# A change to a kernel

A Trainium2 kernel in raw Bass. Each change is traced through the code before it is run; then its result is given, and at the end why.

## The inputs

From the reference program:

~~~python
D_MODEL = 1024
BATCH = 1
SEQ = 256
DEPTH = 2
N_A_LAYERS = DEPTH // 2
N_B_LAYERS = DEPTH - N_A_LAYERS
HEAD_DIM = 64
N_HEADS_A = D_MODEL // HEAD_DIM
WIDTH_A = N_HEADS_A * HEAD_DIM
DECAY_LORA = 64
ICLR_LORA = 64
N_HEADS_B = D_MODEL // HEAD_DIM
WIDTH_B = N_HEADS_B * HEAD_DIM
MOBA_BLOCK = 256
MOBA_TOPK = 3
QUERY_CHUNK = 16
ROPE_THETA = 500000.0
ROPE_DIM = HEAD_DIM // 4
RMS_EPS = 1e-6
GN_EPS = 64e-5
NEG = -1e30
DEPTH_2 = 1
N_META = 16
EPS = 1e-6
BLOCK = 128
D_RNN = D_MODEL
RG_BLOCKS = 8
RG_BS = D_RNN // RG_BLOCKS
CONV_W = 4
RG_C = 8.0
MLA_HEADS = 16
Q_LORA = 384
KV_LORA = 256
QK_NOPE = 64
QK_ROPE = 32
V_DIM = 64
ROPE_BASE = 10000.0
PEER_HEADS = 8
PEER_NKEYS = 128
PEER_EXPERTS = PEER_NKEYS * PEER_NKEYS
PEER_QDIM = 256
PEER_TOPK = 16
IN_SIZES = (D_RNN, D_RNN, Q_LORA, KV_LORA, QK_ROPE, D_MODEL, D_MODEL)
IN_SPLITS = tuple(int(s) for s in np.cumsum(IN_SIZES)[:-1])
D_IN = int(sum(IN_SIZES))
_drawn_inputs = setup_inputs
def setup_inputs(seed=0):
    out = dict(first_inputs(seed))
    for name, value in second_inputs(seed + 1).items():
        if name != "x":
            out[name + "_2"] = value
    return out
def setup_inputs(seed=0):
    import zlib
    import numpy as np
    out = dict(_drawn_inputs(seed))
    spreads = {}
    factors = {'gn_w_a': 3.192,
     'gn_b_a': 3.029,
     'norm_kv': 5.745,
     'k_norm': 6.43,
     'norm_b': 5.958,
     'q_norm_b': 8.0,
     'norm1_g_2': 15.472,
     'rg_ba_2': 64.0,
     'rg_bx_2': 64.0,
     'q_norm_g_2': 34.015,
     'kv_norm_g_2': 41.901,
     'norm2_g_2': 121.979,
     'final_g_2': 183.979,
     'conv_b_2': 8.0}
    for name, (base, spread) in spreads.items():
        noise = np.random.default_rng([zlib.crc32(name.encode()), seed]).standard_normal(out[name].shape)
        drawn = base * np.exp(spread * noise) if base else spread * noise
        out[name] = jnp.asarray(drawn.astype(out[name].dtype))
    for name, factor in factors.items():
        out[name] = (out[name] * factor).astype(out[name].dtype)
    return out
~~~

## The kernel

This version passes the check below. Parts that the changes do not touch are left out, as marked.

~~~python
from contextlib import ExitStack
import numpy as np
import concourse.bass as bass
from concourse import mybir
F32 = mybir.dt.float32
U32 = mybir.dt.uint32
ALU = mybir.AluOpType
ACT = mybir.ActivationFunctionType
AX = mybir.AxisListType
P = 128
D = 1024
KT = D // P
T = 256
NM = 16
S = NM + T
TT = T // P
H = 16
HD = 64
LORA = 64
RMS_EPS = 1e-6
GN_EPS = 64e-5
QL, KVL, ROPE = 384, 256, 32
QT, CT = QL // P, KVL // P
HP = 8
NK = 128
TOPK = 16
MLA_SCALE = float((64 + 32) ** -0.5)
MOBA_SCALE = float(HD ** -0.5)
NEG = -1e30
# ... lines 30 to 35 stand in the diff
    for name in ("k", "v", "r", "g"):
        out += [((name, half, kp), SLOT) for half in range(2) for kp in range(KT // 2)]
        if name == "k":
# ... lines 39 to 50 left out
    out += [(("gr", m), SLOT) for m in range(KT)]
    for m in range(KT):
        out += [(("rnn", m), SLOT), (("gx", m), SLOT)]
# ... lines 54 to 63 stand in the diff
    ("level", 6 * HD), ("level_t", 6 * HD), ("cos_b", T), ("sin_b", T), ("mask_b", 2 * T),
]
CONST_AT, _at = {}, 0
# ... lines 67 to 83 left out
def constants():
    c = np.zeros((P, CONST_N), np.float32)
    def put(name, a):
        at, width = CONST_AT[name]
# ... lines 88 to 125 left out
    row = i % ROPE
    cos, sin = np.cos(ang).T[row % 16], np.sin(ang).T[row % 16] * np.where(row < 16, -1.0, 1.0)[:, None]
    first = (i // ROPE % 2 == 0)[:, None]
# ... lines 129 to 135 left out
def pack_weights(w):
# ... lines 137 to 143 left out
    def tiles(m):
        return m.reshape(-1, P, m.shape[1]).transpose(1, 0, 2).reshape(P, -1)
# ... lines 146 to 155 left out
    wide = {
# ... lines 157 to 166 left out
    for key, width in weight_slots() + first_queries():
# ... lines 168 to 176 left out
        elif key[0] in wide:
# ... lines 178 to 182 left out
class Signal:
    def __init__(self, handle):
        self.handle, self.count = handle, 0
    def up(self):
        self.count += 1
        return self.handle, 1
    def dma(self):
        self.count += 16
        return self.handle, 16
class Core:
    def __init__(self, nc, ctx):
        self.nc, self.ctx = nc, ctx
        self.arena_width = 16 * 2048
        self.arena = self.sbuf("arena", self.arena_width)
        self.ring_flat = self.sbuf("ring", RING * SLOT)
        self.ring = [self.ring_flat[:, i * SLOT:(i + 1) * SLOT] for i in range(RING)]
        self.banks = [ctx.enter_context(nc.psum_tensor(f"bank{i}", [P, 512], F32)) for i in range(8)]
        self.bank_full = [Signal(self.sem(f"bank{i}_full")) for i in range(8)]
        self.bank_free = [Signal(self.sem(f"bank{i}_free")) for i in range(8)]
        self.slot_loaded = [self.sem(f"slot{i}_loaded") for i in range(RING)]
# ... lines 203 to 206 left out
        self.slots = weight_slots()
# ... lines 208 to 210 left out
    def sem(self, name):
        return self.ctx.enter_context(self.nc.semaphore(name))
    def counted(self, name):
        return Signal(self.sem(name))
    def sbuf(self, name, width):
        return self.ctx.enter_context(self.nc.sbuf_tensor(name, [P, width], F32))
    def claim(self, pe, key, b=None):
        if b is None:
            b = self.next_bank
            self.next_bank = (b + 1) % 8
        n = self.bank_full[b].count
        if n:
            pe.wait_ge(self.bank_free[b].handle, n)
        self.bank_at[key] = (b, n + 1)
        self.bank_full[b].count += 1
        return self.banks[b]
    def full(self, key):
        return self.bank_full[self.bank_at[key][0]].handle, 1
    def filled(self, eng, key):
        b, n = self.bank_at[key]
        eng.wait_ge(self.bank_full[b].handle, n)
        return self.banks[b]
    def free(self, key):
        return self.bank_free[self.bank_at[key][0]].handle, 1
    def copied(self, eng, key):
        b, n = self.bank_at[key]
        eng.wait_ge(self.bank_free[b].handle, n)
    def weights(self, pe, key):
        n = self.slot_no[key]
        pe.wait_ge(self.slot_loaded[n % RING], 16 * (n // RING + 1))
        return self.ring[n % RING]
    def used_by(self, key, bank_key):
        b, n = self.bank_at[bank_key]
        self.slot_freed[self.slot_no[key]] = (self.bank_full[b].handle, n)
    def used_now(self, key):
        handle, one = self.weights_used.up()
        self.slot_freed[self.slot_no[key]] = (handle, self.weights_used.count)
        return handle, one
    def load_weights(self, sp, stream, upto):
        while self.slots_issued < min(upto, len(self.slots)):
# ... lines 251 to 253 left out
            width = self.slots[n][1]
            at = P * sum(w for _, w in self.slots[:n])
            src = stream[at:at + P * width].rearrange("(p w) -> p w", p=P)
# ... lines 257 to 262 left out
def tiles(ap, width):
    return ap.rearrange("p (n w) -> p n w", w=width)
# ... lines 265 to 267 left out
    def part(name, a=0, b=None):
        at, w = CONST_AT[name]
# ... lines 270 to 273 left out
        at = VEC_AT[name][0] + n
# ... lines 275 to 277 left out
    claim, full, filled, free, copied, link = core.claim, core.full, core.filled, core.free, core.copied, core.link
    cst, vec, rows, small = cst_of(g), vec_of(g), g.rows, g.small
# ... lines 280 to 283 left out
    K, V, R, G, SIG, A, KK, tmp = (unit[6 + i] for i in range(8))
# ... lines 285 to 297 left out
    rstd, state = g.wide[:, 0:T], tiles(g.wide, P)
    carry = small[:, 0:KT]
    key_norm, bonus, mean, inv_dev = (small[:, 32 * i:32 * i + 32] for i in range(1, 5))
# ... lines 301 to 307 left out
    def sig(name):
        return core.counted("a_" + name)
    tree_sum = sig("tree_sum")
    squared, rms_ready, mixed, low_ready, ones_set = sig("squared"), sig("rms"), sig("mixed"), sig("low"), sig("ones")
# ... lines 312 to 320 left out
        bank = claim(pe, "ss_a")
# ... lines 322 to 345 left out
        slot = core.weights(pe, "lora")
# ... lines 347 to 375 left out
        bank = claim(pe, "carry")
# ... lines 377 to 390 left out
                        mm = nc.tensor.transpose(bank[:, i * P:(i + 1) * P], tok(src, t)[:, j * P:(j + 1) * P], cst("ident"))
# ... lines 392 to 537 left out
                    mm = nc.tensor.transpose(bank[:, i * P:(i + 1) * P], tok(A, t)[:, j * P:(j + 1) * P], cst("ident"))
# ... lines 539 to 571 left out
        bank = filled(act, "ss_a")
# ... lines 573 to 580 left out
        bank = filled(act, ("lora", "w"))
        nc.scalar.activation(tw["w"][0:LORA, :], bank[0:LORA, 0:T], ACT.Tanh).then_inc(*free(("lora", "w")))
        bank = filled(act, ("lora", "a"))
# ... lines 584 to 606 left out
        bank = filled(act, "carry")
        nc.scalar.activation(carry, bank[:, 0:KT], ACT.Exp).then_inc(*free("carry"))
        for half in range(2):
# ... lines 610 to 693 left out
        def lk(ins):
            link(dve, "dve", ins)
# ... lines 696 to 743 left out
        lk(nc.vector.scalar_tensor_tensor(out=K, in0=tmp, scalar=1.0, in1=K, op0=ALU.add, op1=ALU.mult))
# ... lines 745 to 761 left out
        for half in range(2):
# ... lines 763 to 936 left out
        first = 2 * P
# ... lines 938 to 945 left out
def moba(nc, core, g, block):
    claim, full, filled, free, copied, link = core.claim, core.full, core.filled, core.free, core.copied, core.link
    cst, vec = cst_of(g), vec_of(g)
    unit = [core.arena[:, 2048 * i:2048 * (i + 1)] for i in range(16)]
    x = tiles(g.res, S)[:, :, NM:]
    rstd = g.rstd_b
# ... lines 952 to 960 left out
    def sig(name):
        return core.counted("b_" + name)
# ... lines 963 to 1008 left out
        bank = claim(pe, ("ss_b", 1))
# ... lines 1010 to 1023 left out
        for half in range(2):
# ... lines 1025 to 1059 left out
        def scores(j):
            banks = [claim(pe, ("s_b", 2 * j + p), p) for p in range(2)]
            qT, kT = ([tiles(rotated[name], T)[p * HD:(p + 1) * HD, j, :] for p in range(2)] for name in ("qb", "kb"))
            for p in range(2):
                nc.tensor.matmul(banks[p][:, 0:P], qT[p][:, 0:P], kT[p][:, 0:P], start=True, stop=True)
            for p in range(2):
                nc.tensor.matmul(banks[p][:, P:W3], qT[p][:, P:T], kT[p], start=True, stop=True).then_inc(*full(("s_b", 2 * j + p)))
        def turn(h):
            pe.wait_ge(probs.handle, h + 1)
            key = ("pt_b", h)
            bank = claim(pe, key, 3 + h % 2)
            for i in range(3):
                mm = nc.tensor.transpose(bank[:, i * P:(i + 1) * P], SC[:, h * W3 + i * P:h * W3 + (i + 1) * P], cst("ident"))
            mm.then_inc(*full(key))
        def weigh(h):
            copied(pe, ("pt_b", h))
            key = ("o_b", h // 4)
            if h % 4 == 0:
                claim(pe, key, 6 + h // 4 % 2)
            bank = core.banks[core.bank_at[key][0]]
            pt = PT[:, h * W3:(h + 1) * W3]
            out = [bank[:, (4 * t + h % 4) * HD:(4 * t + h % 4 + 1) * HD] for t in range(2)]
            v = [V[:, t * D + h * HD:t * D + (h + 1) * HD] for t in range(2)]
            nc.tensor.matmul(out[0], pt[:, 0:P], v[0], start=True, stop=True)
            nc.tensor.matmul(out[1], pt[:, P:2 * P], v[0], start=True, stop=False)
            mm = nc.tensor.matmul(out[1], pt[:, 2 * P:W3], v[1], start=False, stop=True)
            if h % 4 == 3:
                mm.then_inc(*full(key))
        parts = iter(range(16))
# ... lines 1089 to 1110 left out
                    mm = nc.tensor.transpose(bank[:, i * P:(i + 1) * P], O[:, t * D + j * P:t * D + (j + 1) * P], cst("ident"))
# ... lines 1112 to 1136 left out
    def _(act):
        bank = filled(act, ("ss_b", 1))
# ... lines 1139 to 1143 left out
        def root(name, p):
            bank = filled(act, (name, "sum", p))
            nc.scalar.activation(pair(sq[name], p), bank[:, :], ACT.Sqrt, bias=g.eps[:, 0:1], scale=1.0 / HD)\
              .then_inc(*free((name, "sum", p)))
# ... lines 1148 to 1155 left out
        for half in range(2):
# ... lines 1157 to 1163 left out
        def exps(h):
            act.wait_ge(masked.handle, h + 1)
            for t in range(2):
                at = slice(h * W3, h * W3 + P) if t == 0 else slice(h * W3 + P, (h + 1) * W3)
                n = 2 * h + t
                ins = nc.scalar.activation(SC[:, at], SC[:, at], ACT.Exp, bias=row_max[:, n:n + 1], scale=MOBA_SCALE,
                                           accum_out=den[:, n:n + 1])
# ... lines 1171 to 1182 left out
        first = NM + P
# ... lines 1184 to 1195 left out
    def _(dve):
        def lk(ins):
            link(dve, "dve", ins)
# ... lines 1199 to 1206 left out
        def scale(name, p):
# ... lines 1208 to 1211 left out
        def turn(name, p):
            bank = filled(dve, (name, "rot", p))
            cos, sin = (cst(n).unsqueeze(1).to_broadcast([P, 2, T]) for n in ("cos_b", "sin_b"))
            dve.wait_ge(scaled[name].handle, p + 1)
            nc.vector.tensor_tensor(tiles(pair(scratch, p), T), tiles(pair(raw[name], p), T), cos, ALU.mult)
            lk(nc.vector.tensor_tensor(tiles(pair(rotated[name], p), T), tiles(bank[:, :], T), sin, ALU.mult))
            nc.vector.tensor_tensor(pair(rotated[name], p), pair(rotated[name], p), pair(scratch, p), ALU.add)\
              .then_inc(*rotated_up.up())
            dve.wait_ge(rotated_up.handle, rotated_up.count)
            dve.sem_inc(*free((name, "rot", p)))
# ... lines 1222 to 1232 left out
        def mask(h):
            bank = filled(dve, ("s_b", h))
            for t in range(2):
                at = slice(0, P) if t == 0 else slice(P, W3)
                width = P * (t + 1)
                ins = nc.vector.tensor_tensor_reduce(
                    out=SC[:, h * W3 + at.start:h * W3 + at.stop], in0=bank[:, at], in1=cst("mask_b", t * T, t * T + width),
                    scale=1.0, scalar=-3e38, op0=ALU.add, op1=ALU.max, accum_out=row_max[:, 2 * h + t:2 * h + t + 1])
# ... lines 1241 to 1247 left out
        def divide(n):
            bank = filled(dve, ("o_b", n))
            dve.wait_ge(probs.handle, 4 * n + 4)
            part = den[:, 8 * n:8 * n + 8]
# ... lines 1252 to 1282 left out
        first = NM + P
        def norm_first(j):
            nc.vector.scalar_tensor_tensor(out=g.second_in[:, j, 0:first], in0=tiles(g.res, S)[:, j, 0:first], scalar=vec("norm1", j),
                                           in1=g.rstd_c[:, 0:first], op0=ALU.mult, op1=ALU.mult).then_inc(*g.normed_c.up())
# ... lines 1287 to 1312 left out
    def _(sp):
        core.load_weights(sp, g.stream, core.slot_no[("out_b", KT - 1)] + 1 + RING)
def second_mix(nc, core, g, block):
    claim, full, filled, free, copied, link = core.claim, core.full, core.filled, core.free, core.copied, core.link
    cst, vec = cst_of(g), vec_of(g)
    taken = [0]
    def carve(width):
        taken[0] += width
        return core.arena[:, taken[0] - width:taken[0]]
# ... lines 1322 to 1327 left out
    XR = tiles(XRP, S + 4)
    CQ, CKV = tiles(carve(QT * T), T), tiles(carve(CT * S), S)
    K2, Q2 = tiles(carve(H * S), S), tiles(carve(H * T), T)
    VT, VM = carve(TT * D), carve(D)
# ... lines 1332 to 1349 left out
    rstd, q_dev, kv_dev = g.rstd_c, g.wide[:, S:S + T], g.wide[:, S + T:2 * S + T]
# ... lines 1351 to 1353 left out
    def sig(name):
        return core.counted("c_" + name)
    rgw_loaded, lam_exp, lam_in, decay_ready = (sig(n) for n in ("rgw_loaded", "lam_exp", "lam_in", "decay"))
    q_squared, kv_squared, q_normed, kv_normed = sig("q_squared"), sig("kv_squared"), sig("q_normed"), sig("kv_normed")
    padded, convolved, gated, log_decay, tanh_done, one_less, roots, rnn_ready = (
        sig(n) for n in ("padded", "convolved", "gated", "log_decay", "tanh", "one_less", "roots", "rnn"))
    kr_ready, k_ready, q_ready = sig("kr"), sig("k"), sig("q")
    masked, probs, o_ready = sig("masked"), sig("probs"), sig("o")
    FILL = list(range(12)) + [13, 15, 17, 18]
# ... lines 1363 to 1368 stand in the diff
            if bank is None:
                bank = claim(pe, (name, m))
            slot = core.weights(pe, (name, m))
# ... lines 1372 to 1376 left out
        def first_panel(m, t):
            slot = core.weights(pe, ("cq", m))
# ... lines 1379 to 1387 left out
        bank = claim(pe, ("ss_c", 1))
# ... lines 1389 to 1401 left out
        bank = claim(pe, "ss_q")
# ... lines 1403 to 1406 left out
        bank = claim(pe, "ss_kv")
# ... lines 1408 to 1417 left out
        parts = ((0, NM), (NM, P), (NM + P, P))
        for half in range(2):
            slot = core.weights(pe, ("vm", half))
# ... lines 1421 to 1437 left out
        for m in range(KT):
            bank = claim(pe, ("q2", m))
            panel("q2", m, CQ, QT, T, bank=bank)
            panel("q2", m, CQ, QT, T, first=T, bank=bank, at=QT * P).then_inc(*full(("q2", m)))
# ... lines 1442 to 1445 left out
        def scores(h):
            key = ("s_c", h)
            bank = claim(pe, key, h % 2)
            at = 0
            for t in range(TT):
                mm = nc.tensor.matmul(bank[:, at:at + KEYS[t]], Q2[:, h, t * P:(t + 1) * P], K2[:, h, 0:KEYS[t]],
                                      start=True, stop=True)
                at += KEYS[t]
            mm.then_inc(*full(key))
        def turn(h):
            pe.wait_ge(probs.handle, h + 1)
            p = SC[:, h * SW:(h + 1) * SW]
            key = ("pt_c", h)
            bank = claim(pe, key, 3 + h % 2)
            for i, at in enumerate((NM, KEYS[0] + NM, KEYS[0] + NM + P)):
                mm = nc.tensor.transpose(bank[:, i * P:(i + 1) * P], p[:, at:at + P], cst("ident"))
            mm.then_inc(*full(key))
            key = ("pm_c", h // 2)
            if h % 2 == 0:
                claim(pe, key, 5)
            bank = core.banks[core.bank_at[key][0]]
            for t, at in enumerate((0, KEYS[0])):
                mm = nc.tensor.transpose(bank[0:NM, (h % 2) * T + t * P:(h % 2) * T + (t + 1) * P], p[:, at:at + NM], cst("ident"))
            if h % 2:
                mm.then_inc(*full(key))
        def weigh(h):
            copied(pe, ("pt_c", h))
            key = ("o_c", h // 4)
            if h % 4 == 0:
                claim(pe, key, 6 + h // 4 % 2)
            bank = core.banks[core.bank_at[key][0]]
            def out(h, t):
                return bank[:, (4 * t + h % 4) * HD:(4 * t + h % 4 + 1) * HD]
            pt = PT[:, h * 3 * P:(h + 1) * 3 * P]
            v = [VT[:, t * D + h * HD:t * D + (h + 1) * HD] for t in range(2)]
            nc.tensor.matmul(out(h, 0), pt[:, 0:P], v[0], start=h % 4 == 0, stop=False)
            nc.tensor.matmul(out(h, 1), pt[:, P:2 * P], v[0], start=False, stop=False)
            nc.tensor.matmul(out(h, 1), pt[:, 2 * P:3 * P], v[1], start=False, stop=False)
            if h % 4 == 3:
                for i in range(h - 3, h + 1):
                    copied(pe, ("pm_c", i // 2))
                    pm, vm = PM[:, i % 8 * T:(i % 8 + 1) * T], VM[0:NM, i * HD:(i + 1) * HD]
                    nc.tensor.matmul(out(i, 0), pm[:, 0:P], vm, start=False, stop=False)
                    mm = nc.tensor.matmul(out(i, 1), pm[:, P:T], vm, start=False, stop=i == h)
                mm.then_inc(*full(key))
        def fill(n):
            m = n // 2
            key = ("rnn", m)
            if n % 2 == 0:
                panel("gx", m, tokens, KT, T, first=T, bank=claim(pe, key, 2)).then_inc(*core.used_now(("gx", m)))
            else:
                pe.wait_ge(rnn_ready.handle, 1)
                panel("rnn", m, tiles(GR, T), KT, T, bank=core.banks[2]).then_inc(*full(key))
# ... lines 1499 to 1516 left out
        panel("ga", 0, tokens, KT, T, first=T, bank=claim(pe, ("att", 0))).then_inc(*core.used_now(("ga", 0)))
# ... lines 1518 to 1524 left out
                    mm = nc.tensor.transpose(bank[:, i * P:(i + 1) * P], O[t][:, j * P:(j + 1) * P], cst("ident"))
                mm.then_inc(*full(key))
        copied(pe, ("turn", "o_c", TT - 1, 1))
        panel("att", 0, OT, KT, T, bank=core.banks[core.bank_at["att", 0][0]]).then_inc(*full(("att", 0)))
        core.used_by(("att", 0), ("att", 0))
        for m in range(1, KT):
# ... lines 1531 to 1533 left out
            panel("ga", m, tokens, KT, T, first=T, bank=bank).then_inc(*full(key))
            core.used_by(("ga", m), key)
        pe.wait_ge(mixed_ready.handle, KT)
# ... lines 1537 to 1540 left out
    def _(act):
        bank = filled(act, ("ss_c", 1))
# ... lines 1543 to 1555 left out
        bank = filled(act, "ss_q")
        nc.scalar.activation(q_dev, bank[:, 0:T], ACT.Sqrt, bias=g.eps[:, 0:1], scale=1.0 / QL).then_inc(*free("ss_q"))
        bank = filled(act, "ss_kv")
# ... lines 1559 to 1566 left out
        for half in range(2):
# ... lines 1568 to 1586 left out
        nc.scalar.activation(AA, AA, ACT.Sqrt, scale=-1.0).then_inc(*roots.up())
# ... lines 1588 to 1590 left out
        def exps(h):
            act.wait_ge(masked.handle, h + 1)
            at = h * SW
            for t in range(TT):
                n = 2 * h + t
                ins = nc.scalar.activation(SC[:, at:at + KEYS[t]], SC[:, at:at + KEYS[t]], ACT.Exp, bias=row_max[:, n:n + 1],
                                           scale=MLA_SCALE, accum_out=den[:, n:n + 1])
# ... lines 1598 to 1623 left out
    def _(dve):
        def lk(ins):
            link(dve, "dve", ins)
        copied(dve, ("ss_c", 1))
        lk(nc.vector.reciprocal(rstd[:, NM + P:S], rstd[:, NM + P:S]))
        for j in range(KT):
            nc.vector.scalar_tensor_tensor(out=N1[:, j, NM + P:S], in0=x[:, j, P:T], scalar=vec("norm1", j),
                                           in1=rstd[:, NM + P:S], op0=ALU.mult, op1=ALU.mult).then_inc(*g.normed_c.up())
        lk(nc.vector.tensor_scalar(lam_t[1], lam, -1.0, None, ALU.mult))
        nc.vector.tensor_tensor(lam_t[0], lam, lam_t[1], ALU.max).then_inc(*lam_in.up())
        banks = [filled(dve, ("kr", m)) for m in range(2)]
        lk(nc.vector.tensor_tensor(AA[:, 0:S], banks[1][:, 0:S], cst("rope_w"), ALU.mult))
        dve.sem_inc(*free(("kr", 1)))
        nc.vector.tensor_tensor(KR, banks[0][:, 0:S], cst("rope_m"), ALU.mult).then_inc(*free(("kr", 0)))
# ... lines 1638 to 1654 left out
        for part in range(2):
            copied(dve, ("xr", 4 * part + 3))
            for k in range(4):
                for j in range(4 * part, 4 * part + 4):
                    w, src = vec("conv_w", k * KT + j), XR[:, j, k:k + S]
# ... lines 1660 to 1709 left out
        def mask(h):
            bank = filled(dve, ("s_c", h))
            at = 0
            for t in range(TT):
                ins = nc.vector.tensor_tensor_reduce(
                    out=SC[:, h * SW + at:h * SW + at + KEYS[t]], in0=bank[:, at:at + KEYS[t]],
                    in1=cst("mask_m", t * S, t * S + KEYS[t]), scale=1.0, scalar=-3e38, op0=ALU.add, op1=ALU.max,
                    accum_out=row_max[:, 2 * h + t:2 * h + t + 1])
# ... lines 1718 to 1722 left out
        def divide(n):
            bank = filled(dve, ("o_c", n))
            part = den[:, 8 * n:8 * n + 8]
# ... lines 1726 to 1749 left out
        for m in range(KT):
# ... lines 1751 to 1756 left out
            nc.vector.tensor_tensor(Y[:, at], share[m], ST[:, at], ALU.add).then_inc(*mixed_ready.up())
        for m in range(KT):
# ... lines 1759 to 1762 left out
            nc.vector.tensor_scalar(g.n2[:, m, 0:P], x[:, m, 0:P], vec("norm2", m), None, ALU.mult).then_inc(*g.gained.up())
    @block.gpsimd
    def _(pool):
# ... lines 1766 to 1770 left out
    def _(sp):
        sp.dma_start(RGW, g.names["rg_w"]).then_inc(*rgw_loaded.dma())
        core.load_weights(sp, g.stream, core.slot_no[("mix", KT - 1)] + 1)
        at = P * sum(width for _, width in core.slots)
        for m in range(FIRST):
            src = g.stream[at + m * P * SLOT:at + (m + 1) * P * SLOT].rearrange("(p w) -> p w", p=P)
            sp.dma_start(g.first_wq[:, m * SLOT:(m + 1) * SLOT], src).then_inc(*g.first_loaded.dma())
def experts(nc, core, g, block):
    claim, full, filled, free, copied, link = core.claim, core.full, core.filled, core.free, core.copied, core.link
    cst, vec = cst_of(g), vec_of(g)
    taken = [0]
    def carve(width):
        taken[0] += width
        return core.arena[:, taken[0] - width:taken[0]]
# ... lines 1785 to 1797 stand in the diff
    first_flat = carve(FIRST * SLOT)
    keys = carve(2 * NK)
    diag_flat = carve(ND * P)
    diag = [diag_flat[:, n * P:(n + 1) * P] for n in range(ND)]
    w = [carve(TOPK * TOPK) for _ in range(5)]
    top, at_f = [carve(TOPK) for _ in range(2)], [carve(TOPK) for _ in range(2)]
    at_u, sel, digit = carve(2 * TOPK).bitcast(U32), carve(TOPK).bitcast(U32), carve(2 * TOPK)
    digit_u = carve(2 * TOPK).bitcast(U32)
    index_f, lead = carve(TOPK), carve(TOPK)
# ... lines 1807 to 1813 stand in the diff
    free_now = [g.row_pair] + [g.cst[:, spent + n * ROW:spent + (n + 1) * ROW] for n in range(2)] + low_slots
    free_now += [carve(ROW) for _ in range((mixed_at - taken[0]) // ROW)]
    free_later = [n2_flat] + [core.ring_flat[:, n * ROW:(n + 1) * ROW] for n in range(RING * SLOT // ROW)]
    free_turned = [g.res[:, 0:ROW], first_flat, core.arena[:, mixed_at:mixed_at + ROW]]
    TURNED = len(free_now)
    places = free_now + free_turned + free_later
    seat, turn_no, before = [], [], []
    order, uses, latest = list(range(len(free_now))), [0] * len(places), [None] * len(places)
    for i in range(N * TOPK):
# ... lines 1823 to 1829 left out
        turn_no.append(uses[s])
        before.append(latest[s])
# ... lines 1832 to 1850 stand in the diff
        return ap[:, t * D:(t + 1) * D]
    def arrived(eng, i):
        eng.wait_ge(landed[seat[i]].handle, 16 * (turn_no[i] + 1))
    def key_half(i):
        return places[seat[i]][:, 0:D]
# ... lines 1856 to 1858 left out
    def _(pe):
        spare = [0]
# ... lines 1861 to 1863 left out
        def first_query(m, t):
            key = ("wq", m, t)
            bank = take(key)
            for k in range(KT):
                if m == 0:
                    pe.wait_ge(g.gained.handle, KT + 1 if t else k + 1)
# ... lines 1870 to 1872 left out
        def mix_second(quad):
            key = ("mix", 1, quad)
            bank = take(key)
            for i in range(4):
                m = 4 * quad + i
                slot = core.weights(pe, ("mix", m))
# ... lines 1879 to 1882 left out
                    mm.then_inc(*core.used_now(("mix", m)))
            mm.then_inc(*full(key))
# ... lines 1885 to 1896 stand in the diff
            bank = take(key)
            for i in range(2):
                copied(pe, ("wq", 2 * h + i) if h else ("wq", i, t))
                mm = nc.tensor.matmul(bank[:, i * NK:(i + 1) * NK], QT_[:, 2 * h + i, t * P:(t + 1) * P],
                                      keys[:, i * NK:(i + 1) * NK], start=True, stop=True)
            mm.then_inc(*full(key))
        def turn(name, src, t):
            for quad in range(2):
                key = ("turn", name, t, quad)
                bank = take(key)
                for i in range(4):
                    mm = nc.tensor.transpose(bank[:, i * P:(i + 1) * P], src[:, 4 * quad + i, t * P:(t + 1) * P], cst("ident"))
                mm.then_inc(*full(key))
        pe.wait_ge(g.first_loaded.handle, 16 * FIRST)
        first_query(0, 0)
        first_query(1, 0)
        pe.wait_ge(keys_loaded.handle, 16)
        scores(0)
        turn("n2", n2, 0)
# ... lines 1916 to 1950 stand in the diff
    def _(act):
        def first_query(m, t):
            key = ("wq", m, t)
            bank = filled(act, key)
# ... lines 1955 to 1961 stand in the diff
        def query(m):
            bank = filled(act, ("wq", m))
            nc.scalar.activation(QT_[:, m, :], bank[:, 0:T], ACT.Copy).then_inc(*free(("wq", m)))
        def scores(n):
            bank = filled(act, ("score", n))
            if n >= NSC:
                act.wait_ge(routed.handle, n - NSC + 1)
            nc.scalar.activation(score[n % NSC], bank[:, 0:2 * NK], ACT.Copy).then_inc(*free(("score", n)))
        def turn(name, dst, t):
            for quad in range(2):
                key = ("turn", name, t, quad)
                bank = filled(act, key)
                nc.scalar.activation(dst[:, t * D + quad * 512:t * D + (quad + 1) * 512], bank[:, :], ACT.Copy)\
                  .then_inc(*free(key))
        def exps(n):
            h, t = UNITS[n]
            act.wait_ge(routed.handle, n + 1)
            act.wait_ge(scale_ready.handle, t + 1)
# ... lines 1980 to 1993 stand in the diff
        turn("n2", X2, 0)
# ... lines 1995 to 2032 stand in the diff
                if n == HP and q == 4:
                    deviate(0)
            if n + 2 < N:
                exps(n + 2)
        nc.scalar.activation(dev[:, 2 * TT:2 * TT + 1], g.eps[:, 0:1], ACT.Sqrt)
# ... lines 2038 to 2043 stand in the diff
            link(dve, "dve", ins)
        def by_row(ap):
            return ap.unsqueeze(2).to_broadcast([P, TOPK, TOPK])
# ... lines 2047 to 2057 left out
        def route(n):
# ... lines 2059 to 2082 left out
            dve.wait_ge(routed.handle, n + 1)
        def weigh(n):
            dve.wait_ge(exped.handle, n + 1)
# ... lines 2086 to 2116 stand in the diff
        for _ in route(0):
            pass
        scale(0)
# ... lines 2120 to 2123 left out
            nc.vector.tensor_tensor(at, at, tiles(bank[:, :], P), ALU.add).then_inc(*free(key))
        for quad in range(2):
# ... lines 2126 to 2162 stand in the diff
            if i % TOPK == 0:
                pool.wait_ge(routed.handle, i // TOPK + 1)
            if i == 0:
                pool.wait_ge(g.rows_reloaded.handle, 32)
            if i == TURNED:
                filled(pool, ("turn", "x", TT - 1, 1))
            if i == LATER:
                filled(pool, ("wq", 2 * HP - 1))
            if before[i] is not None:
                pool.wait_ge(used.handle, before[i] + 1)
            pool.indirect_dma_start(out=places[seat[i]], out_offset=None, in_=g.names["peer"],
                                    in_offset=bass.IndirectOffsetOnAxis(ap=index[:, i:i + 1], axis=0))\
                .then_inc(*landed[seat[i]].dma())
# ... lines 2176 to 2188 stand in the diff
def build(nc, names, out, stages=9):
    with ExitStack() as ctx:
        core = Core(nc, ctx)
        g = Globals()
        g.res = core.sbuf("res", KT * S)[:, :]
        g.cst = core.sbuf("cst", CONST_ROOM)[:, :]
# ... lines 2195 to 2199 left out
        g.wide = core.sbuf("wide", 1024)[:, :]
        g.eps = core.sbuf("eps", 4)[:, :]
        g.lora2 = core.arena[:, 12 * 2048:13 * 2048]
        g.res_in, g.cst_in, g.vec_in, g.low2_in = names["res"], names["cst"], names["vec"], names["low2"]
        g.stream = names["stream"]
        g.names = names
        g.out = out
        g.row = lambda n: names["rows"][n:n + 1, :].to_broadcast([P, D])
# ... lines 2208 to 2210 left out
        squares_b, first = core.arena[:, 15 * 2048:16 * 2048], NM + P
# ... lines 2212 to 2218 left out
        g.n2 = tiles(core.arena[:, 0:KT * T], T)
        g.first_wq = core.arena[:, FIRST_AT:FIRST_AT + FIRST * SLOT]
        g.gained, g.first_loaded = (core.counted(n) for n in ("gained", "first_loaded"))
# ... lines 2222 to 2254 left out
~~~

## The check

Each version is built for the chip and then run in the instruction-level simulator with its race detector on. The run must end, and the outputs must be finite and agree with the reference within bounds. A version can fail by a data race, a semaphore race, a deadlock, NaN or inf, wrong values, a read of memory that it has not written, or a refusal by the build. The simulator fills memory that was never written with NaN and refuses most reads of bytes that still belong to an earlier tile.

## Change 1, to the kernel above

~~~diff
--- before.py
+++ after.py
@@ -30,6 +30,7 @@
 SLOT = 1024
 RING = 8
 FIRST = 2
+EARLY = 7
 FIRST_AT = 17152
 def weight_slots():
     out = []
@@ -54,10 +55,10 @@
     for m in range(KT):
         out += [(("att", m), SLOT), (("ga", m), SLOT)]
     out += [(("mix", m), SLOT) for m in range(KT)]
-    out += [(("wq", m), SLOT) for m in range(FIRST, 2 * HP)]
+    out += [(("wq", m), SLOT) for m in range(EARLY, 2 * HP)]
     return out
 def first_queries():
-    return [(("wq", m), SLOT) for m in range(FIRST)]
+    return [(("wq", m), SLOT) for m in range(EARLY)]
 CONST_WIDTHS = [
     ("ident", P), ("ones", P), ("iota", TOPK), ("rope_m", S), ("rope_w", S), ("mask_m", 2 * S),
     ("headones", P), ("rotate", P), ("cum_in", P), ("cum_ex", P), ("carry", 2), ("tri", 3 * P), ("ident_c", HD),
@@ -1363,6 +1364,7 @@
     def side(h):
         return slice(HD * (h % 2), HD * (h % 2) + HD)
     gate_sigmoid, mixed_ready = sig("gate_sigmoid"), sig("mixed")
+    g.mixed_ready = mixed_ready
     @block.tensor
     def _(pe):
         def panel(name, m, src, kt, width, first=0, bank=None, last=True, cols=P, at=0):
@@ -1785,13 +1787,13 @@
     UNITS = [(h, t) for t in range(TT) for h in range(HP)]
     N = len(UNITS)
     ND, NSC, ROW = 8, 3, 2 * D
-    EARLY = 6
     LATER = 72
     x = tiles(g.res, S)[:, :, NM:]
     n2_flat = carve(KT * T)
     n2 = g.n2
     X2, R = carve(TT * D), carve(TT * D)
-    QT_ = tiles(carve(2 * HP * T), T)
+    QT_flat = carve(2 * HP * T)
+    QT_ = tiles(QT_flat, T)
     low_slots = [carve(ROW) for _ in range(3)]
     score = [carve(2 * NK) for _ in range(NSC)]
     assert taken[0] == FIRST_AT
@@ -1807,7 +1809,7 @@
     chosen = carve(N * TOPK)
     index = carve(N * TOPK).bitcast(U32)
     weight, dots, act_out = (carve(N * TOPK) for _ in range(3))
-    total, dev, rstd = carve(N), carve(2 * TT + 1), carve(TT)
+    total, dev, rstd, mean = carve(N), carve(2 * TT + 1), carve(TT), carve(TT)
     final_g = g.rows[2]
     spent = SPENT_LATE
     mixed_at = core.arena_width - 304 - KT * T
@@ -1832,19 +1834,28 @@
         uses[s] += 1
         latest[s] = i
     PAIRS = TOPK // 2
+    early_at = {2: QT_flat[:, 4 * T:8 * T], 3: QT_flat[:, 8 * T:12 * T], 4: QT_flat[:, 12 * T:16 * T],
+                5: X2[:, D:2 * D], 6: g.wide[:, 0:SLOT]}
     def asks(n, q):
         m = n * PAIRS + q
-        return m % 3 == 2 and EARLY + m // 3 < 2 * HP
+        if n == 0:
+            return q in (0, 2, 5, 6)
+        return m % 3 == 0 and m // 3 < 11
     def sig(name):
         return core.counted("d_" + name)
-    keys_loaded, row_loaded, squared, deviated, scale_ready = (
-        sig(n) for n in ("keys_loaded", "row_loaded", "squared", "deviated", "scale"))
+    keys_loaded, row_loaded, early_loaded, squared, deviated, scale_ready = (
+        sig(n) for n in ("keys_loaded", "row_loaded", "early_loaded", "squared", "deviated", "scale"))
     routed, exped, weighed, dotted, activated, coef_ready = (
         sig(n) for n in ("routed", "exp", "weighed", "dotted", "activated", "coef"))
     used, diag_ready = sig("used"), sig("diag")
     landed = [sig(f"landed{n}") for n in range(len(places))]
-    summed, final_sq, mean_sq, final_dev, out_ready, stored = (
-        sig(n) for n in ("summed", "final_sq", "mean_sq", "final_dev", "out", "stored"))
+    half_summed, final_sq, mean_sq, final_dev, inverse, weighted, out_ready, last_ready, stored = (
+        sig(n) for n in ("half_summed", "final_sq", "mean_sq", "final_dev", "inverse", "weighted", "out", "last", "stored"))
+    def parts(n, q):
+        i = n * TOPK + 2 * q
+        if i + 2 == N * TOPK:
+            return [slice(i, i + 1), slice(i + 1, i + 2)]
+        return [slice(i, i + 2)]
     def unit(ap, n):
         return ap[:, n * TOPK:(n + 1) * TOPK]
     def half(ap, t):
@@ -1885,12 +1896,13 @@
             core.used_by(("mix", m), key)
         def query(m):
             key = ("wq", m)
-            slot = core.weights(pe, key)
+            slot = early_at[m] if m < EARLY else core.weights(pe, key)
             bank = take(key)
             for k in range(KT):
                 mm = nc.tensor.matmul(bank[:, 0:T], slot[:, k * P:(k + 1) * P], n2[:, k, :], start=k == 0, stop=k == KT - 1)
             mm.then_inc(*full(key))
-            core.used_by(key, key)
+            if m >= EARLY:
+                core.used_by(key, key)
         def scores(n):
             h, t = UNITS[n]
             key = ("score", n)
@@ -1916,35 +1928,40 @@
         turn("x", x, 0)
         mix_second(0)
         mix_second(1)
+        pe.wait_ge(g.gained.handle, KT + 1)
+        turn("x", x, 1)
         first_query(0, 1)
         first_query(1, 1)
-        turn("x", x, 1)
-        turn("n2", n2, 1)
+        pe.wait_ge(early_loaded.handle, 16 * len(early_at))
         query(2)
         query(3)
         scores(1)
-        later = EARLY
+        later = 4
         for n, (h, t) in enumerate(UNITS):
             if h == 0:
                 for b in range(2):
-                    claim(pe, ("sum", t, b), 2 * t + b)
+                    bank = claim(pe, ("sum", t, b), 2 * t + b)
+                    copied(pe, ("turn", "x", t, b))
+                    nc.tensor.matmul(bank[:, :], cst("ident"), half(R, t)[:, b * 512:(b + 1) * 512], start=True, stop=False)
             for q in range(PAIRS):
                 for k in (2 * q, 2 * q + 1):
                     i = n * TOPK + k
                     arrived(pe, i)
                     pe.wait_ge(diag_ready.handle, i + 1)
-                    first, last = h == 0 and k == 0, h == HP - 1 and k == TOPK - 1
+                    last = h == HP - 1 and k == TOPK - 1
                     for b in range(2):
                         mm = nc.tensor.matmul(core.banks[2 * t + b][:, :], diag[i % ND], value_half(i, b),
-                                              start=first, stop=last)
+                                              start=False, stop=last)
+                        if last and b == 0:
+                            mm.then_inc(*half_summed.up())
                     mm.then_inc(*used.up())
-                if n == 0 and q < 2:
-                    query(4 + q)
-                if n == 0 and q == 2:
-                    scores(2)
                 if asks(n, q):
                     query(later)
                     later += 1
+                if n == 0 and q == 2:
+                    scores(2)
+                if n == 1 and q == 1:
+                    turn("n2", n2, 1)
             if n + 3 < N:
                 scores(n + 3)
     @block.scalar
@@ -1955,7 +1972,8 @@
             nc.scalar.activation(QT_[:, m, t * P:(t + 1) * P], bank[:, 0:P], ACT.Copy).then_inc(*free(key))
         def root(t):
             copied(act, ("turn", "x", t, 1))
-            nc.scalar.activation(diag_flat, half(R, t), ACT.Square, accum_out=rstd[:, t:t + 1]).then_inc(*squared.up())
+            spare = half(X2, 1) if t else diag_flat
+            nc.scalar.activation(spare, half(R, t), ACT.Square, accum_out=rstd[:, t:t + 1]).then_inc(*squared.up())
             act.wait_ge(squared.handle, t + 1)
             nc.scalar.activation(rstd[:, t:t + 1], rstd[:, t:t + 1], ACT.Sqrt, bias=g.eps[:, 0:1], scale=1.0 / D)\
               .then_inc(*deviated.up())
@@ -1980,14 +1998,25 @@
             nc.scalar.activation(unit(weight, n), unit(weight, n), ACT.Exp, scale=rstd[:, t:t + 1],
                                  accum_out=total[:, n:n + 1]).then_inc(*exped.up())
         def square(t, b):
-            act.wait_ge(summed.handle, 2 * t + b + 1)
+            if b:
+                act.wait_ge(used.handle, (t + 1) * HP * TOPK)
+            else:
+                act.wait_ge(half_summed.handle, t + 1)
             at = slice(b * 512, (b + 1) * 512)
-            nc.scalar.activation(half(X2, t)[:, at], half(R, t)[:, at], ACT.Square, accum_out=dev[:, 2 * t + b:2 * t + b + 1])\
+            nc.scalar.activation(half(X2, t)[:, at], core.banks[2 * t + b][:, :], ACT.Square, accum_out=dev[:, 2 * t + b:2 * t + b + 1])\
               .then_inc(*final_sq.up())
         def deviate(t):
             act.wait_ge(mean_sq.handle, t + 1)
-            nc.scalar.activation(dev[:, 2 * t:2 * t + 1], dev[:, 2 * t:2 * t + 1], ACT.Sqrt, bias=g.eps[:, 0:1], scale=1.0 / D)\
+            act.wait_ge(final_sq.handle, 2 * t + 2)
+            nc.scalar.activation(dev[:, 2 * t:2 * t + 1], dev[:, 2 * t + 1:2 * t + 2], ACT.Sqrt, bias=mean[:, t:t + 1], scale=1.0 / D)\
               .then_inc(*final_dev.up())
+        def store_first(t):
+            act.wait_ge(weighted.handle, 2 * t + 1)
+            act.wait_ge(inverse.handle, t + 1)
+            out = half(R, t)[:, 0:512]
+            nc.scalar.activation(out, out, ACT.Copy, scale=dev[:, 2 * t:2 * t + 1]).then_inc(*last_ready.up())
+            act.wait_ge(last_ready.handle, 1)
+            act.dma_start(g.out[t * P:(t + 1) * P, 0:512], out).then_inc(*stored.dma())
         first_query(0, 0)
         first_query(1, 0)
         scores(0)
@@ -1995,38 +2024,39 @@
         turn("x", R, 0)
         root(0)
         exps(0)
+        turn("x", R, 1)
         first_query(0, 1)
         first_query(1, 1)
-        turn("x", R, 1)
-        root(1)
-        turn("n2", X2, 1)
         query(2)
-        query(3)
-        scores(1)
-        later, asked = EARLY, False
+        later, asked = 4, False
         for n, (h, t) in enumerate(UNITS):
             for q in range(PAIRS):
-                i = n * TOPK + 2 * q
-                act.wait_ge(dotted.handle, i + 2)
-                nc.scalar.activation(act_out[:, i:i + 2], dots[:, i:i + 2], ACT.Gelu_apprx_tanh, scale=rstd[:, t:t + 1])\
-                  .then_inc(*activated.up())
-                if q == 0 and 2 < n + 2 < N:
-                    scores(n + 2)
-                act.wait_ge(coef_ready.handle, n * PAIRS + q + 1)
-                for i in (i, i + 1):
-                    if i >= ND:
-                        act.wait_ge(used.handle, i - ND + 1)
-                    nc.scalar.activation(diag[i % ND], cst("ident"), ACT.Copy, scale=act_out[:, i:i + 1])\
-                      .then_inc(*diag_ready.up())
-                if n == 0 and q in (1, 2):
-                    query(3 + q)
+                for part in parts(n, q):
+                    act.wait_ge(dotted.handle, part.stop)
+                    nc.scalar.activation(act_out[:, part], dots[:, part], ACT.Gelu_apprx_tanh, scale=rstd[:, t:t + 1])\
+                      .then_inc(*activated.up())
+                    if q == 0 and 2 < n + 2 < N:
+                        scores(n + 2)
+                    act.wait_ge(coef_ready.handle, activated.count)
+                    for i in range(part.start, part.stop):
+                        if i >= ND:
+                            act.wait_ge(used.handle, i - ND + 1)
+                        nc.scalar.activation(diag[i % ND], cst("ident"), ACT.Copy, scale=act_out[:, i:i + 1])\
+                          .then_inc(*diag_ready.up())
+                if n == 0 and q == 0:
+                    query(3)
+                    scores(1)
+                if asked:
+                    query(later)
+                    later += 1
                 if n == 0 and q == 3:
                     scores(2)
                 if n == 0 and q == 4:
                     exps(1)
-                if asked:
-                    query(later)
-                    later += 1
+                if n == 1 and q == 2:
+                    root(1)
+                if n == 1 and q == 4:
+                    turn("n2", X2, 1)
                 asked = asks(n, q)
                 if n == HP and q in (2, 3):
                     square(0, q - 2)
@@ -2038,6 +2068,7 @@
         square(1, 0)
         square(1, 1)
         deviate(1)
+        store_first(1)
     @block.vector
     def _(dve):
         def lk(ins):
@@ -2086,31 +2117,30 @@
             lk(nc.vector.reciprocal(total[:, n:n + 1], total[:, n:n + 1]))
             nc.vector.tensor_scalar(unit(weight, n), unit(weight, n), total[:, n:n + 1], None, ALU.mult).then_inc(*weighed.up())
             dve.wait_ge(weighed.handle, n + 1)
-        def coefficients(n, q):
-            i = n * TOPK + 2 * q
-            dve.wait_ge(activated.handle, n * PAIRS + q + 1)
-            nc.vector.tensor_tensor(act_out[:, i:i + 2], act_out[:, i:i + 2], weight[:, i:i + 2], ALU.mult)\
-              .then_inc(*coef_ready.up())
-        def add_up(t):
-            dve.wait_ge(used.handle, (t + 1) * HP * TOPK)
-            copied(dve, ("turn", "x", t, 1))
-            for b in range(2):
-                at = half(R, t)[:, b * 512:(b + 1) * 512]
-                nc.vector.tensor_tensor(at, at, core.banks[2 * t + b][:, :], ALU.add).then_inc(*summed.up())
-        def mean(t):
-            dve.wait_ge(final_sq.handle, 2 * t + 2)
-            nc.vector.tensor_tensor(dev[:, 2 * t:2 * t + 1], dev[:, 2 * t:2 * t + 1], dev[:, 2 * t + 1:2 * t + 2], ALU.add)\
+        def coefficients(part):
+            dve.wait_ge(activated.handle, coef_ready.count + 1)
+            nc.vector.tensor_tensor(act_out[:, part], act_out[:, part], weight[:, part], ALU.mult).then_inc(*coef_ready.up())
+        def weigh_out(t, b):
+            if b:
+                dve.wait_ge(used.handle, (t + 1) * HP * TOPK)
+            else:
+                dve.wait_ge(half_summed.handle, t + 1)
+            dve.wait_ge(row_loaded.handle, 16)
+            at = slice(b * 512, (b + 1) * 512)
+            nc.vector.tensor_tensor(half(R, t)[:, at], core.banks[2 * t + b][:, :], final_g[:, at], ALU.mult).then_inc(*weighted.up())
+        def mean_of_first(t):
+            dve.wait_ge(final_sq.handle, 2 * t + 1)
+            nc.vector.tensor_scalar(mean[:, t:t + 1], dev[:, 2 * t:2 * t + 1], 1.0 / D, RMS_EPS, ALU.mult, ALU.add)\
               .then_inc(*mean_sq.up())
-        def scale_out(t):
+        def invert(t):
             d = dev[:, 2 * t:2 * t + 1]
             dve.wait_ge(final_dev.handle, t + 1)
-            dve.wait_ge(row_loaded.handle, 16)
-            dve.wait_ge(summed.handle, 2 * t + 2)
-            lk(nc.vector.reciprocal(d, d))
-            for b in range(2):
-                at = slice(b * 512, (b + 1) * 512)
-                nc.vector.scalar_tensor_tensor(out=half(R, t)[:, at], in0=half(R, t)[:, at], scalar=d, in1=final_g[:, at],
-                                               op0=ALU.mult, op1=ALU.mult).then_inc(*out_ready.up())
+            nc.vector.reciprocal(d, d).then_inc(*inverse.up())
+            dve.wait_ge(inverse.handle, t + 1)
+        def scale_out(t, b):
+            dve.wait_ge(weighted.handle, 2 * t + b + 1)
+            out = half(R, t)[:, b * 512:(b + 1) * 512]
+            nc.vector.tensor_scalar(out, out, dev[:, 2 * t:2 * t + 1], None, ALU.mult).then_inc(*out_ready.up())
         def scale(t):
             dve.wait_ge(deviated.handle, t + 1)
             nc.vector.reciprocal(rstd[:, t:t + 1], rstd[:, t:t + 1]).then_inc(*scale_ready.up())
@@ -2126,37 +2156,46 @@
             copied(dve, ("mix", 1, quad))
         gain = g.vec[:, VEC_AT["norm2"][0]:VEC_AT["norm2"][0] + KT].unsqueeze(2).to_broadcast([P, KT, P])
         nc.vector.tensor_tensor(n2[:, :, P:T], x[:, :, P:T], gain, ALU.mult).then_inc(*g.gained.up())
+        second = route(1)
         for n, (h, t) in enumerate(UNITS):
             routing = route(n + 2) if n + 2 < N else iter(())
             if h == 0:
                 copied(dve, ("turn", "n2", t, 1))
             for q in range(PAIRS):
-                for i in (n * TOPK + 2 * q, n * TOPK + 2 * q + 1):
-                    arrived(dve, i)
-                    row = key_half(i)
-                    ins = nc.vector.tensor_tensor_reduce(out=row, in0=row, in1=half(X2, t), scale=1.0, scalar=0.0, op0=ALU.mult,
-                                                         op1=ALU.add, accum_out=dots[:, i:i + 1])
-                    ins.then_inc(*dotted.up())
-                if q == 0:
-                    weigh(n)
-                for _ in range(3 if n else 5 if q >= 4 else 0):
-                    next(routing, None)
-                coefficients(n, q)
-                if n == 0 and q == 2:
-                    for _ in route(1):
-                        pass
+                for part in parts(n, q):
+                    for i in range(part.start, part.stop):
+                        arrived(dve, i)
+                        row = key_half(i)
+                        ins = nc.vector.tensor_tensor_reduce(out=row, in0=row, in1=half(X2, t), scale=1.0, scalar=0.0,
+                                                             op0=ALU.mult, op1=ALU.add, accum_out=dots[:, i:i + 1])
+                        ins.then_inc(*dotted.up())
+                    if q == 0:
+                        weigh(n)
+                    for _ in range(3 if n else 5 if q >= 4 else 0):
+                        next(routing, None)
+                    for _ in range(3 if n == 0 and 1 <= q < 4 else 0):
+                        next(second, None)
+                    coefficients(part)
+                for _ in range(4 if n == 0 and 1 <= q < 4 else 0):
+                    next(second, None)
+                if n == 2 and q == 0:
                     scale(1)
                 if n == HP and q == 1:
-                    add_up(0)
+                    weigh_out(0, 0)
+                    weigh_out(0, 1)
                 if n == HP and q == 3:
-                    mean(0)
+                    mean_of_first(0)
                 if n == HP and q == 5:
-                    scale_out(0)
+                    invert(0)
+                    scale_out(0, 0)
+                    scale_out(0, 1)
             for _ in routing:
                 pass
-        add_up(1)
-        mean(1)
-        scale_out(1)
+        weigh_out(1, 0)
+        mean_of_first(1)
+        weigh_out(1, 1)
+        invert(1)
+        scale_out(1, 1)
     @block.gpsimd
     def _(pool):
         for i in range(N * TOPK):
@@ -2176,13 +2215,18 @@
     @block.sync
     def _(sp):
         sp.dma_start(keys, g.names["keys"]).then_inc(*keys_loaded.dma())
+        at = P * sum(width for _, width in core.slots)
+        for n, m in enumerate((4, 5, 6, 2, 3)):
+            if n == 3:
+                sp.wait_ge(g.mixed_ready.handle, KT)
+            src = g.stream[at + m * P * SLOT:at + (m + 1) * P * SLOT].rearrange("(p w) -> p w", p=P)
+            sp.dma_start(early_at[m], src).then_inc(*early_loaded.dma())
         sp.dma_start(final_g, g.row(5)).then_inc(*row_loaded.dma())
         core.load_weights(sp, g.stream, len(core.slots))
-        for t in range(TT):
-            for b in range(2):
-                at = slice(b * 512, (b + 1) * 512)
-                sp.wait_ge(out_ready.handle, 2 * t + b + 1)
-                sp.dma_start(g.out[t * P:(t + 1) * P, at], half(R, t)[:, at]).then_inc(*stored.dma())
+        for n, (t, b) in enumerate(((0, 0), (0, 1), (1, 1))):
+            at = slice(b * 512, (b + 1) * 512)
+            sp.wait_ge(out_ready.handle, n + 1)
+            sp.dma_start(g.out[t * P:(t + 1) * P, at], half(R, t)[:, at]).then_inc(*stored.dma())
         sp.wait_ge(stored.handle, 32 * TT)
 class Globals:
     pass
~~~

### Trace

1. The hunks in order.
   - `EARLY = 7` becomes a module constant, and the stream order of the `wq` weights changes.
   - `g.mixed_ready` is exported from `second_mix`.
   - `QT_flat` is named and `mean` adds two arena columns.
   - `early_at` holds weights 2 to 6 in `QT_flat`, `X2` and `g.wide`. `asks`, the semaphores and `parts` change.
   - PE: `query` reads `early_at`. `turn("x", x, 1)` moves ahead of `first_query(0, 1)`, and `turn("n2", n2, 1)` moves to unit 1. An identity matmul seeds the sum banks.
   - ACT: `root(1)` uses `half(X2, 1)` as scratch, `square` reads banks 0 to 3, and `store_first` is new. The loop order changes.
   - DVE: `weigh_out`, `mean_of_first` and `invert` are new, and `route(1)` is spread out.
   - SP: five early loads are added and three output stores remain.

2. Space. `taken` at FIRST_AT is 17152. Adding 2048 + 256 + 1024 + 1280 + 64 + 80 + 32 + 32 + 256 + 256 + 768 + 16 + 5 + 2 gives 23271, and the new `mean` makes 23273. `mixed_at` is 32768 - 304 - 2048 = 30416. (30416 - 23273) // 2048 = 3, the same as before. So `free_now` has 1 + 2 + 3 + 3 = 9 places and `TURNED` is 9. This closes.

3. Query count. At n = 0, `q in (0, 2, 5, 6)` gives queries 4 to 7. After that m = 9, 12, ..., 30 gives 8 to 15. `scores(2)` follows `query(5)` at q = 2, and `scores(3)` follows query 7. `scores(4)` follows queries 8 and 9, and `scores(7)` after unit 4 follows 15 (m = 30). Every score has its queries.

4. Can the early weights be overwritten before use? `early_at[2]` is QT_ columns m = 4 to 7, and ACT `query(4)` writes there only after `filled(act, ("wq", 4))`. PE issues that matmul after `query(2)`, and the Trainium skill (TensorE) says matmuls complete in program order. Queries 8 and 12 overwrite weights 3 and 4 later in the same way. `early_at[5]` is `half(X2, 1)`. `root(1)` writes it at n = 1, q = 2, after ACT took query 5 at n = 0, q = 3. This closes. The earlier owners of those bytes in `second_mix` are partly in lines left out.

5. Does PE/ACT ordering deadlock? PE's `scores(1)` waits for the copy of wq 3. ACT makes that copy after its q = 0 diagonals, which need only DVE, gathers and `route(0)`. PE's `scores(2)` needs wq 5, which ACT copies at q = 3. There i = 6, 7 is below ND, so no `used` wait applies. In unit 1, PE turns `n2` at q = 1, and ACT reads it at q = 4, needing `used` only up to 18. No cycle appears. `route(1)` gets 3 × (3 + 4) = 21 `next` calls. Its yield count is in lines left out.

6. The seed. `start=True` with `ident` writes all 512 columns of the bank, and every later matmul has `start=False`. `copied(pe, ("turn", "x", t, b))` covers the R half it reads. This closes. The output semaphore `stored` reaches 3 × 16 + 16 = 64 = `32 * TT`, which also closes.

7. What did the moved `turn("x", x, 1)` guard? Pool has `if i == TURNED: filled(pool, ("turn", "x", TT - 1, 1))`, which opens `free_turned = [g.res[:, 0:ROW], first_flat, ...]`. `first_flat` is arena 17152 to 19200, the same bytes as `g.first_wq`, read by `first_query(m, t)`. Before the change the order was `first_query(0, 1)`, `first_query(1, 1)`, `turn("x", x, 1)`. The full signal of that turn therefore implied that both first queries had finished reading. After the change the turn comes first.

8. Is there another wait to protect `first_flat`? A gather before `LATER` waits for `routed`, for `rows_reloaded`, for the turn, and for `used` only when `before[i]` is not None. On first use of a seat `before[i]` is None. `routed` of 1 comes from unit 0, whose score precedes all of this. So a first gather into `first_flat`, near i = 10, can be issued while PE still runs sixteen first-query matmuls from those bytes. The seat choice itself is in lines left out. If the new places came only after reused ones, a `used` wait on an earlier gather would order them. The wait placed exactly at `TURNED`, where the nine free places run out, suggests that the fresh places are taken there.

9. The tail, t = 1. ACT `square(1, 0)` waits `half_summed` of 2 and reads `core.banks[2]`. DVE `weigh_out(1, 0)` waits the same value and reads the same bank on all partitions. Nothing orders the two. For b = 1 both wait `used` of 256. DVE first waits for `final_sq` of 3 in `mean_of_first`, and ACT goes straight from its first square to the second, so the two reads of bank 3 may also overlap. The Trainium skill (PSUM) states that ScalarE and VectorE reads of one bank × quadrant collide, reads against reads included.

10. Is t = 0 safe from that? DVE runs `weigh_out(0, ...)` at n = 8, q = 1. ACT runs `square(0, 0)` at q = 2, after a `dotted` count that DVE raises later in its FIFO queue. Those are ordered, so only t = 1 is exposed.

11. Ranking. The first-met fault is the gather write into `first_flat` against the PE reads of first weights 0 and 1, since the guarding turn was moved ahead of them. The second is the same-bank reading of banks 2 and 3 at the tail. Both are unordered accesses to the same memory, and no earlier hang or unwritten read was found. The forecast is a data race.

Verdict before the run: it fails with a data race (chance of passing: 12 in 100).

### Result

The version failed with a data race.

~~~text
RaceCondition: Single-core race (core 0)
WRITE(arena) without proper synchronization with prior op READ(arena) which is PE instruction #3145, but this WRITE is only synchronized with PE instructions through #3144. The current op is SDMA packets on SWDGE queue 0 (qPoolDynamic) engines 0,1,2,3,4,5,6,7,8,9,10,11,12,13,14,15 (#12 on engine 0).
Prior Instruction I-6422 :  PE Matmult wait:S[gained]>=9 out=[dt.float32@bank4_set:[[512, 128], [1, 128]]] in=[dt.float32@arena_set+128:[[32768, 128], [1, 128]], dt.float32@arena_set+17152:[[32768, 128], [1, 128]]] start_tensor_calc=True stop_tensor_calc=False tile_size=(128, 128) tile_position=(0, 0) 
Current Instruction I-10563 :  PL DMACopy out=[dt.float32@arena_set+17152:[[32768, 128], [1, 2048]]] in=[dt.float32@peer_in_set:[[2048, 16384], [1, 2048]], dt.uint32@arena_set+22234:[[32768, 128], [1, 1]], R[Pool_last_index_10561]] queue=qPoolDynamic mode=Copy oob_is_err=True cce_op=AluOpType.bypass single_packet=False ant_dge_precooked=False  update:S[d_landed10]+=16
~~~

## Trying a fix

Steps 7 and 8 found it: PE #3145, I-6422, is `first_query(0, 1)` reading arena column 17152, while gather I-10563 on `landed10` is ordered only through #3144, the moved turn. Pool must wait for `("wq", 1, 1)`. Step 9's overlapping bank reads are mended too.

~~~diff
--- before.py
+++ after.py
@@ -2192,8 +2192,8 @@
             for _ in routing:
                 pass
+        mean_of_first(1)
         weigh_out(1, 0)
-        mean_of_first(1)
+        invert(1)
         weigh_out(1, 1)
-        invert(1)
         scale_out(1, 1)
     @block.gpsimd
@@ -2205,5 +2205,5 @@
                 pool.wait_ge(g.rows_reloaded.handle, 32)
             if i == TURNED:
-                filled(pool, ("turn", "x", TT - 1, 1))
+                filled(pool, ("wq", 1, TT - 1))
             if i == LATER:
                 filled(pool, ("wq", 2 * HP - 1))
~~~

The last first query follows both first-weight reads and the moved turn on PE, so its count covers every reader named. It needs no gather, so no cycle arises. At the tail, `final_sq` 3 and `final_dev` 2 now precede the reads of banks 2 and 3 by DVE; ACT waits for neither read before these signals. The yields of `route(1)` and left-out lines remain the main risk. Chance of passing: 77 in 100.

The patched version passed the check.

The pass confirms the order of the gather into `first_flat`; no run tested the tail hunk alone, so it is not proven, and the patched version was not run on a chip. The patch cures the fault. It gives up gather 9 starting after the turn alone, and the tail overlap of `square` and `weigh_out`. `weigh_out(1, 1)` needs `final_sq` 4, yet now also waits behind `invert(1)`.

## Why change 1 failed

Engines are unsynchronized, so a write by one over bytes that another reads needs a wait covering the last reader; the message applies this rule. Before the change, the signal of `turn("x", x, 1)` came after both first queries and vouched for their reads. A chip could be harmed: peer rows may replace weights still being read. No run on a chip shows it (not run).

The trace in hindsight. Steps 7 and 8 decided it. Step 8 rested on left-out lines for the seat choice; the message settles it, with gather 10 on place 10. Step 5 left the yield count of `route` open. The run of the patched version ended, so the 21 calls bring `routed` to 2, which `exps(1)` needs before unit 0 can finish. Step 9's second fault, ACT and DVE reading banks 2 and 3 together, is likely real by the Trainium skill's PSUM page, but no run reported it. The patched version does not have it: the DVE reads now come after `final_sq` 3 and `final_dev` 2.

To carry over. When a change moves an instruction whose signal another engine waits on, list every earlier read or write that the signal also vouched for, and check that whatever relied on it on another engine or queue is still ordered after that access, directly or through other waits.
